# A change to a kernel

A Trainium2 kernel in Tile for eight cores. Each change is traced through the code before it is run; then its result is given, and at the end why.

## The inputs

From the reference program:

~~~python
D_MODEL = 1024
BATCH = 1
SEQ = 1024
DEPTH = 1
GRID_W = 64
CTX_LEN = 256
HEAD_DIM = 64
W_SC = D_MODEL // 4
W_NA = D_MODEL // 2
NA_HEADS = W_NA // HEAD_DIM
W_CF = D_MODEL // 4
D_MIX = W_SC + W_NA + W_CF
SC_K = 3
CF_K = 31
NA_ROWS = 8
NA_COLS = 16
NORM_EPS = 1e-6
LN_EPS = 1e-5
PROJ_SIZES = [W_SC] * 4 + [W_NA] * 4 + [W_CF] * 3
PROJ_SPLITS = [int(s) for s in np.cumsum(PROJ_SIZES)[:-1]]
D_PROJ = int(sum(PROJ_SIZES))
kernel_name = "hybrid_conv_natten_conformer_dit"
_first_inputs = setup_float32
_narrow_inputs = setup_float32
_drawn_inputs = setup_float32
def setup_float32(seed: int = 0) -> dict:
    key = jax.random.key(0)
    ks = jax.random.split(key, 16)
    f32 = jnp.float32
    nrm = lambda k, shape, s: (jax.random.normal(k, shape, f32) * s).astype(f32)
    return {
        "x": nrm(ks[0], (BATCH, SEQ, D_MODEL), 1.0),
        "c": nrm(ks[1], (BATCH, D_MODEL), 1.0),
        "ctx": nrm(ks[2], (BATCH, CTX_LEN, D_MODEL), 1.0),
        "c_ctx": nrm(ks[3], (D_MODEL,), 1.0),
        "norm_g": 1.0 + nrm(ks[4], (DEPTH, D_MODEL), 0.02),
        "w_ada": nrm(ks[5], (DEPTH, D_MODEL, 3 * D_MODEL), 0.5 * D_MODEL ** -0.5),
        "b_ada": nrm(ks[6], (DEPTH, 3 * D_MODEL), 0.02),
        "w_in": nrm(ks[7], (DEPTH, D_MODEL, D_PROJ), D_MODEL ** -0.5),
        "conv_sc": nrm(ks[8], (DEPTH, SC_K, W_SC), SC_K ** -0.5),
        "rpb": nrm(ks[9], (DEPTH, NA_HEADS, 2 * NA_ROWS - 1, 2 * NA_COLS - 1), 0.1),
        "conv_cf": nrm(ks[10], (DEPTH, CF_K, W_CF), CF_K ** -0.5),
        "conv_cf_b": nrm(ks[11], (DEPTH, W_CF), 0.02),
        "ln_cf_g": 1.0 + nrm(ks[12], (DEPTH, W_CF), 0.02),
        "ln_cf_b": nrm(ks[13], (DEPTH, W_CF), 0.02),
        "w_out": nrm(ks[14], (DEPTH, D_MIX, D_MODEL), D_MIX ** -0.5),
        "final_g": 1.0 + nrm(ks[15], (D_MODEL,), 0.02),
    }
def setup_float32(seed=0):
    import zlib
    import numpy as np
    out = dict(_first_inputs(seed))
    spreads = {}
    factors = {'ctx': 14.622,
     'norm_g': 8.0,
     'b_ada': 4.896,
     'rpb': 200.0,
     'conv_cf_b': 200.0,
     'ln_cf_g': 200.0,
     'ln_cf_b': 200.0,
     'final_g': 24.03,
     'c_ctx': 3.816,
     'conv_cf': 5.678}
    for name, (base, spread) in spreads.items():
        noise = np.random.default_rng([zlib.crc32(name.encode()), seed]).standard_normal(out[name].shape)
        drawn = base * np.exp(spread * noise) if base else spread * noise
        out[name] = __import__('jax').numpy.asarray(drawn.astype(out[name].dtype))
    for name, factor in factors.items():
        out[name] = (out[name] * factor).astype(out[name].dtype)
    return out
def setup_float32(seed=0):
    out = dict(_narrow_inputs(seed))
    wider = {'rpb': 12.0, 'ln_cf_g': 12.0, 'ln_cf_b': 10.6, 'final_g': 3.26}
    for name, times in wider.items():
        mean = out[name].mean()
        out[name] = (mean + times * (out[name] - mean)).astype(out[name].dtype)
    return out
def setup_float32(seed=0):
    import zlib
    import numpy as np
    out = dict(_drawn_inputs(seed))
    spreads = {}
    factors = {'ctx': 8.0, 'c_ctx': 8.0}
    for name, (base, spread) in spreads.items():
        noise = np.random.default_rng([zlib.crc32(name.encode()), seed]).standard_normal(out[name].shape)
        drawn = base * np.exp(spread * noise) if base else spread * noise
        out[name] = __import__('jax').numpy.asarray(drawn.astype(out[name].dtype))
    for name, factor in factors.items():
        out[name] = (out[name] * factor).astype(out[name].dtype)
    return out
def setup_inputs():
    return {k: jnp.asarray(v).astype(jnp.bfloat16) for k, v in setup_float32(0).items()}
~~~

## The kernel

This version passes the check below.

~~~python
import numpy as np
import concourse.bass as bass
from concourse import mybir
from concourse.masks import make_identity
from concourse.replica_groups import get_cc_xor_peer_info
BF = mybir.dt.bfloat16
FH = mybir.dt.float16
F32 = mybir.dt.float32
ACT = mybir.ActivationFunctionType
ALU = mybir.AluOpType
AX = mybir.AxisListType
ET = mybir.EngineType
G8 = [list(range(8))]
MESH = ("core_a", "core_b", "hbm")
NEG = -1.0e30
HS = 16.0
PAIRS = [
    (0, 0, 8, 7), (4, 0, 10, None), (8, 4, 10, None), (12, 8, 8, 3),
    (1, 0, 8, 6), (5, 1, 10, None), (9, 5, 10, None), (13, 8, 8, 2),
]
PADL = 64
ARMS = 512
def input_shard_spec():
    return {
        "x": (None, MESH, None),
        "ctx": (None, MESH, None),
        "w_ada": (None, None, MESH),
        "b_ada": (None, MESH),
        "rpb": (None, MESH, None, None),
        "conv_sc": (None, None, MESH),
        "conv_cf": (None, None, MESH),
        "conv_cf_b": (None, MESH),
    }
def _consts():
    c = np.zeros((128, 128 + 32 + 64 + 64), np.float32)
    for s in range(4):
        c[32 * s : 32 * s + 32, 32 * s : 32 * s + 32] = 1.0 / 256
        c[32 * s : 32 * s + 32, 128:160] = np.eye(32)
    for qc in range(64):
        cs = min(max(qc - 8, 0), 48)
        for a in range(2):
            c[64 * a + 63 - qc, 160 + cs : 160 + cs + 16] = 1.0
    c[:, 224:288] = (1.0 - c[:, 160:224]) * NEG
    return c
def kernel(tc, ins, outs):
    import ml_dtypes
    nc = tc.nc
    x, ctx, w_in, w_out = ins["x"][0], ins["ctx"][0], ins["w_in"][0], ins["w_out"][0]
    cst = nc.inline_tensor(_consts().astype(ml_dtypes.bfloat16), name="kconst")
    rpd = nc.dram_tensor("rpb_pad", [PADL + 465 + 111], BF)
    sb_cm = tc.sbuf_pool(name="sb", bufs=1)
    wk_cm = tc.sbuf_pool(name="wk", bufs=2)
    ps_cm = tc.psum_pool(name="ps", bufs=1)
    sched = tc.manual_schedule(engines={ET.PE, ET.DVE, ET.Activation, ET.Pool, ET.SP})
    with sb_cm as sb, wk_cm as wk, ps_cm as ps:
        sched.__enter__()
        def S_tile(name):
            return ps.tile([128, 1024], F32, name=name, tag="S", bufs=1)
        def PT_tile(name, shape, dt):
            return ps.tile(shape, dt, name=name, tag="PT", bufs=2)
        def Z_tile(name, shape, dt=F32):
            return ps.tile(shape, dt, name=name, tag="Z", bufs=2)
        def O_tile(name, shape, dt=F32):
            return ps.tile(shape, dt, name=name, tag="O", bufs=2)
        def T(name, shape, dt=F32):
            return sb.tile(shape, dt, name=name)
        dma = nc.sync.dma_start
        xb = T("xb", [128, 1024], BF)
        dma(out=xb[:], in_=x[:, :])
        ba = T("ba", [1, 384], BF)
        nc.scalar.dma_start(out=ba[:], in_=ins["b_ada"][:, :])
        ngr = T("ngr", [8, 128], BF)
        nc.scalar.dma_start(out=ngr[:], in_=ins["norm_g"][0].rearrange("(k p) -> k p", p=128))
        wa = T("wa", [128, 8, 384], BF)
        wav = ins["w_ada"][0].rearrange("(p k) n -> p k n", k=8)
        dma(out=wa[:, 0:4], in_=wav[:, 0:4, :])
        cc8 = T("cc8", [128, 2, 8], BF)
        dma(out=cc8[:, 0], in_=ins["c"][0].rearrange("(p k) -> p k", k=8))
        dma(out=cc8[:, 1], in_=ins["c_ctx"].rearrange("(p k) -> p k", k=8))
        dma(out=wa[:, 4:8], in_=wav[:, 4:8, :])
        pid = nc.sync.partition_id()
        wv = w_in.rearrange("(k p) n -> p k n", p=128)
        wna = T("wna", [128, 8, 4, 64], BF)
        wcf = T("wcf", [128, 8, 3, 32], BF)
        wsc = T("wsc", [128, 8, 4, 32], BF)
        off64, off32 = pid * 64, pid * 32
        def load_na(j, c0):
            dma(out=wna[:, :, j], in_=wv[:, :, c0 : c0 + 512][:, :, bass.ds(off64, 64)])
        def load_cf(j):
            dma(out=wcf[:, :, j], in_=wv[:, :, 3072 + 256 * j : 3328 + 256 * j][:, :, bass.ds(off32, 32)])
        def load_sc(j):
            dma(out=wsc[:, :, j], in_=wv[:, :, 256 * j : 256 * j + 256][:, :, bass.ds(off32, 32)])
        load_na(2, 1536)
        load_na(3, 2048)
        cb = T("cb", [32, 1024], BF)
        dma(out=cb[:], in_=ctx[:, :])
        zr = T("zr", [1, 128], BF)
        nc.vector.memset(zr[:], 0.0)
        warm = T("warm", [1, 2])
        nc.vector.memset(warm[:], 0.0)
        nc.scalar.activation(warm[:], warm[:], ACT.Tanh)
        idh = T("idh", [128, 128], FH)
        make_identity(nc, idh[:])
        mhalf = T("mhalf", [128, 4])
        nc.gpsimd.memset(mhalf[:], -0.5)
        twos = T("twos", [1, 2], BF)
        nc.gpsimd.memset(twos[:], 2.0)
        idf = T("idf", [32, 32])
        nc.gpsimd.tensor_copy(idf[:], idh[0:32, 0:32])
        identb = T("identb", [128, 128], BF)
        nc.gpsimd.tensor_copy(identb[:], idh[:])
        ident = identb[:]
        ecf = T("ecf", [128, 40])
        esc = T("esc", [128, 16])
        ucf = T("ucf", [128, 264], BF)
        usc = T("usc", [128, 258], BF)
        for t in (ecf, esc, ucf, usc):
            nc.vector.memset(t[:], 0.0)
        tb = T("tb", [128, 21, 64], BF)
        ti = T("ti", [128, 14, 64], BF)
        te = {b: T(f"te{b}", [128, 12, 64], BF) for b in (3, 6)}
        for t in (tb[:, 0:4], tb[:, 17:21], ti[:, 10:14], te[3][:, 8:12], te[6][:, 8:12]):
            nc.vector.memset(t, 0.0)
        kt = T("kt", [128, 1280], FH)
        qt = T("qt", [128, 2, 8, 64], FH)
        CH = ((0, 1), (1, 2), (3, 2), (5, 3))
        hot = Z_tile("hot", [128, 512])
        def warm_pe(n):
            for _ in range(n):
                nc.tensor.matmul(hot[:, 0:256], lhsT=ident, rhs=ucf[:, 0:256], start=True, stop=True)
        warm_pe(15)
        xts = [T(f"xt{h}", [128, n, 128], FH) for h, (_, n) in enumerate(CH)]
        xes = [T(f"xe{h}", [128, 8, n, 128], FH) for h, (_, n) in enumerate(CH)]
        me = T("me", [128, 8, 3, 2])
        xec = T("xec", [128, 8, 8, 32], FH)
        gx_cm = tc.collective(replica_groups=G8, shared_outs=[t[:] for t in xes] + [me[:], xec[:]], sems=6, alternate_barrier_sems=True)
        gx = gx_cm.__enter__()
        ss = T("ss", [128, 2])
        junk = T("junk", [128, 1024])
        nc.vector.scalar_tensor_tensor(
            junk[:, 512:1024], xb[:, 512:1024], 1.0 / 1024, xb[:, 512:1024], op0=ALU.mult, op1=ALU.mult,
            accum_out=ss[:, 1:2],
        )
        nc.scalar.activation(junk[:, 0:512], xb[:, 0:512], ACT.Square, scale=1.0 / 32, accum_out=ss[:, 0:1])
        ms = T("ms", [128, 1])
        nc.vector.tensor_scalar(ms[:], ss[:, 0:1], ss[:, 1:2], 1e-6, op0=ALU.add, op1=ALU.add)
        rstd = T("rstd", [128, 1])
        nc.gpsimd.tensor_tensor(rstd[:], ms[:], mhalf[:, 0:1], op=ALU.pow)
        tcc = T("tcc", [128, 16])
        c16 = cc8[:].rearrange("p i k -> p (i k)")
        nc.scalar.activation(tcc[:], c16, ACT.Tanh, scale=0.5)
        cs = T("cs", [128, 2, 8], BF)
        nc.vector.scalar_tensor_tensor(cs[:].rearrange("p i k -> p (i k)"), tcc[:], 1.0, c16, op0=ALU.add, op1=ALU.mult)
        ssc = T("ssc", [32, 1])
        junk2 = T("junk2", [32, 1024])
        xn = T("xn", [128, 1024], FH)
        txs = []
        nc.vector.tensor_scalar(xn[:, 0:512], xb[:, 0:512], rstd[:], None, op0=ALU.mult)
        nc.scalar.mul(xn[:, 512:1024], xb[:, 512:1024], rstd[:])
        rps = O_tile("rps", [128, 8], BF)
        nc.tensor.transpose(rps[:], ngr[:, :], ident[0:8, 0:8])
        ng = T("ng", [128, 8])
        nc.vector.tensor_scalar(ng[:], rps[:], 1.0 / HS, None, op0=ALU.mult)
        mps = S_tile("mps")
        mps2 = Z_tile("mps2", [128, 512])
        mout = [mps[:, 0:2], mps[:, 512:514], mps2[:, 0:2]]
        def mod_mm(k0, k1):
            for k in range(k0, k1):
                for j in range(3):
                    nc.tensor.matmul(
                        mout[j], lhsT=wa[:, k, 128 * j : 128 * j + 128], rhs=cs[:, :, k], start=k == 0, stop=False
                    )
        m = T("m", [128, 3, 2])
        mod_mm(0, 4)
        for h, (k0, n) in enumerate(CH):
            txs.append((PT_tile, O_tile)[h % 2](f"tx{h}", [128, n, 128], FH))
            for k in range(n):
                nc.tensor.transpose(txs[h][:, k], xn[:, 128 * (k0 + k) : 128 * (k0 + k) + 128], idh[:])
            (nc.scalar.copy if h % 2 else nc.vector.tensor_copy)(xts[h][:], txs[h][:])
            if h == 1:
                mod_mm(4, 8)
                for j in range(3):
                    nc.tensor.matmul(mout[j], lhsT=ba[:, 128 * j : 128 * j + 128], rhs=twos[:], start=False, stop=True)
                for j in range(3):
                    nc.vector.tensor_scalar(m[:, j], mout[j], 0.5, None, op0=ALU.mult)
        nc.vector.tensor_copy(wna[:, 0, 0:2, 0:1], m[:, 0:1].rearrange("p a b -> p b a"))
        load_na(1, 1024)
        load_na(0, 2560)
        rpo = rpd[:].rearrange("(o n) -> o n", o=1)
        dma(out=rpo[:, 0:PADL], in_=zr[:, 0:PADL])
        dma(out=rpo[:, PADL + 465 :], in_=zr[:, 0:111])
        dma(out=rpo[:, PADL : PADL + 465], in_=ins["rpb"][0].rearrange("h a b -> h (a b)"))
        cvr = T("cvr", [36, 32], BF)
        dma(out=cvr[0:31, :], in_=ins["conv_cf"][0])
        dma(out=cvr[31:34, :], in_=ins["conv_sc"][0])
        dma(out=cvr[34:35, :], in_=ins["conv_cf_b"][:, :])
        lnr = T("lnr", [16, 32], BF)
        dma(out=lnr[0:8, :], in_=ins["ln_cf_g"][0].rearrange("(r c) -> r c", c=32))
        dma(out=lnr[8:16, :], in_=ins["ln_cf_b"][0].rearrange("(r c) -> r c", c=32))
        load_cf(1)
        load_cf(0)
        kc = T("kc", [128, 288], BF)
        dma(out=kc[:], in_=cst[:, :])
        bones, dm, m01, mneg = kc[:, 0:128], kc[:, 128:160], kc[:, 160:224], kc[:, 224:288]
        traw = T("traw", [128, 13, 64], BF)
        for a in range(2):
            off = rpd[:].offset + PADL + 15 - 63 + 31 * (2 - 2 * a)
            dma(
                out=traw[64 * a : 64 * a + 64],
                in_=bass.AP(tensor=rpd[:].tensor, offset=off, ap=[[1, 64], [31, 13], [1, 64]]),
            )
        load_cf(2)
        for j in (2, 0, 3, 1):
            load_sc(j)
        nc.scalar.activation(junk2[:], cb[:], ACT.Square, scale=1.0 / 32, accum_out=ssc[:])
        rstc = T("rstc", [32, 1])
        cn = T("cn", [32, 1024], FH)
        tcx = PT_tile("tcx", [128, 8, 32], FH)
        xtc = T("xtc", [128, 8, 32], FH)
        def send(h):
            gx.remote_dma_broadcast_einops(xes[h][:], xts[h][:], remote_sem=gx.sems[h], repeat="R p k t -> S p R k t")
        send(0)
        gx.remote_dma_broadcast_einops(me[:], m[:], remote_sem=gx.sems[5], repeat="R p j i -> S p R j i")
        send(1)
        warm_pe(14)
        gx.wait_inc(gx.sems[0], 16, acquire=[xes[0][:]])
        gx.wait_inc(gx.sems[5], 16, acquire=[me[:]])
        mev = me[:].rearrange("p r j i -> p (r j) i")
        av = T("av", [128, 8, 2])
        nc.vector.scalar_tensor_tensor(
            av[:], mev[:, 8:16], 1.0, ng[:].unsqueeze(2).broadcast_to([128, 8, 2]), op0=ALU.add, op1=ALU.mult
        )
        shv = T("shv", [128, 8, 2])
        nc.vector.tensor_scalar(shv[:], mev[:, 0:8], 1.0 / HS, None, op0=ALU.mult)
        ht = T("ht", [128, 8, 1024], FH)
        hc = T("hc", [128, 8, 256], FH)
        kvp = S_tile("kvp")
        gqp = [PT_tile(f"gqp{n}", [128, 512], F32) for n in range(2)]
        wkv = lambda k: wna[:, k, 2:4].rearrange("p a b -> p (a b)")
        wgq = lambda k: wna[:, k, 0:2].rearrange("p a b -> p (a b)")
        CK = [(h, k) for h, (_, n) in enumerate(CH) for k in range(n)]
        def mod_x(k):
            nc.vector.tensor_scalar(
                ht[:, k].rearrange("p (r t) -> p r t", r=8), xes[CK[k][0]][:, :, CK[k][1]],
                av[:, k, 0:1], shv[:, k, 0:1], op0=ALU.mult, op1=ALU.add,
            )
        def mod_c(k):
            o, i = hc[:, k].rearrange("p (r t) -> p r t", r=8), xec[:, :, k]
            if k % 2:
                nc.scalar.activation(o, i, ACT.Identity, bias=shv[:, k, 1:2], scale=av[:, k, 1:2])
            else:
                nc.vector.tensor_scalar(o, i, av[:, k, 1:2], shv[:, k, 1:2], op0=ALU.mult, op1=ALU.add)
        def proj(out, w, k):
            for n in range(2):
                nc.tensor.matmul(
                    out[n], lhsT=w(k), rhs=ht[:, k, 512 * n : 512 * n + 512],
                    start=k == 0, stop=k == 7,
                )
        kvs = [kvp[:, 0:512], kvp[:, 512:1024]]
        def wait_x(h):
            gx.wait_inc(gx.sems[h], 16, acquire=[xes[h][:]])
        def kv(k):
            mod_x(k)
            proj(kvs, wkv, k)
        def gq(k):
            proj([g[:] for g in gqp], wgq, k)
        kv(0)
        nc.vector.tensor_scalar(ssc[:], ssc[:], 1e-6, None, op0=ALU.add)
        nc.gpsimd.tensor_tensor(rstc[:], ssc[:], mhalf[0:32, 0:1], op=ALU.pow)
        send(2)
        send(3)
        wait_x(1)
        kv(1)
        kv(2)
        gcol = T("gcol", [128, 8], FH)
        nc.vector.tensor_copy(gcol[:], mev[:, 16:24, 0])
        nc.vector.tensor_scalar(cn[:], cb[:], rstc[:], None, op0=ALU.mult)
        gps = [Z_tile("gps0", [128, 512]), Z_tile("gps1", [128, 512])]
        gbc = T("gbc", [128, 1024], BF)
        for k in range(8):
            nc.tensor.matmul(
                gps[k // 4][:, 128 * (k % 4) : 128 * (k % 4) + 128],
                lhsT=gcol[:, k : k + 1].broadcast_to([128, 128]), rhs=idh[:], start=True, stop=True,
            )
        for n in range(2):
            nc.scalar.copy(gbc[:, 512 * n : 512 * n + 512], gps[n][:])
        for k in range(8):
            nc.tensor.transpose(tcx[:, k], cn[:, 128 * k : 128 * k + 128], idh[0:32, 0:32])
        nc.vector.tensor_copy(xtc[:], tcx[:])
        gx.remote_dma_broadcast_einops(xec[:], xtc[:], remote_sem=gx.sems[4], repeat="R p k t -> S p R k t")
        for k in range(3):
            gq(k)
        wait_x(2)
        for k in range(3, 5):
            kv(k)
            gq(k)
        cvp = O_tile("cvp", [32, 64], BF)
        nc.tensor.transpose(cvp[:, 0:35], cvr[0:35, :], ident[0:35, 0:35])
        nc.tensor.transpose(cvp[:, 48:64], lnr[:], ident[0:16, 0:16])
        cvs = T("cvs", [32, 64])
        nc.scalar.copy(cvs[:, 0:35], cvp[:, 0:35])
        nc.scalar.copy(cvs[:, 48:64], cvp[:, 48:64])
        lns = cvs[:, 48:64]
        wait_x(3)
        for k in range(5, 8):
            kv(k)
        gx.wait_inc(gx.sems[4], 16, acquire=[xec[:]])
        gx_cm.__exit__(None, None, None)
        nc.gpsimd.memset(kt[64:128, :], 0.0)
        nc.gpsimd.memset(qt[64:128], 0.0)
        pairf = T("pairf", [128, 128])
        for n in range(2):
            nc.gpsimd.tensor_tensor(pairf[:, 64 * n : 64 * n + 64], idh[:, 0:64], idh[:, 64:128], op=ALU.add)
        for k in range(8):
            mod_c(k)
        cfb = T("cfb", [128, 1])
        lngb = T("lngb", [128, 16])
        for k in range(5, 8):
            gq(k)
        ckv = O_tile("ckv", [128, 256])
        for k in range(8):
            nc.tensor.matmul(ckv[:], lhsT=wkv(k), rhs=hc[:, k], start=k == 0, stop=k == 7)
        wo = T("wo", [128, 8, 1024], BF)
        nc.gpsimd.tensor_copy(wo[:, 0:8:2, 0:1], xec[:, 0, 0:4, 0:1])
        for j0, r0 in ((6, 768), (4, 0), (0, 256), (2, 512)):
            dma(out=wo[:, j0 : j0 + 2], in_=w_out[r0 : r0 + 256, :].rearrange("(j p) n -> p j n", p=128))
        fgb = T("fgb", [128, 512], BF)
        for n in range(2):
            dma(
                out=fgb[64 * n : 64 * n + 64],
                in_=ins["final_g"][512 * n : 512 * n + 512].rearrange("(o n) -> o n", o=1).broadcast_to([64, 512]),
            )
        def scale_wo(eng, j):
            eng.tensor_tensor(wo[:, j], wo[:, j], gbc[:], op=ALU.mult)
        vt = T("vt", [64, 1280], BF)
        tg = T("tg", [64, 1024])
        g2 = T("g2", [64, 1024])
        for s in range(4):
            q = slice(32 * s, 32 * s + 32)
            nc.vector.tensor_scalar(ecf[q, 4 - s : 35 - s], cvs[:, 0:31], 0.5 * HS, None, op0=ALU.mult)
        nc.vector.tensor_scalar(kt[0:64, 0:1024], kvp[0:64, :], HS / 4, None, op0=ALU.mult)
        nc.scalar.mul(vt[:, 0:1024], kvp[64:128, :], HS)
        for n, eng in ((0, nc.vector.tensor_scalar), (1, None)):
            o = qt[0:64, :, 4 * n : 4 * n + 4]
            i = gqp[n][64:128, :].rearrange("p (s h c) -> p h s c", h=2, c=64)[:, :, :, ::-1]
            if n:
                nc.scalar.mul(o, i, HS / 2)
            else:
                nc.vector.tensor_scalar(o, i, HS / 2, None, op0=ALU.mult)
        for n in range(2):
            nc.scalar.activation(tg[:, 512 * n : 512 * n + 512], gqp[n][0:64, :], ACT.Tanh, scale=0.5 * HS)
        nc.vector.tensor_scalar(kt[0:64, 1024:1280], ckv[0:64, :], HS / 4, None, op0=ALU.mult)
        nc.scalar.mul(vt[:, 1024:1280], ckv[64:128, :], HS)
        nc.vector.tensor_tensor(tb[:, 4:17], traw[:], m01.unsqueeze(1).broadcast_to([128, 13, 64]), op=ALU.mult)
        nc.vector.tensor_tensor(tb[:, 4:17], tb[:, 4:17], mneg.unsqueeze(1).broadcast_to([128, 13, 64]), op=ALU.add)
        wcv = T("wcv", [128, 9, 4, 32], BF)
        wcs = T("wcs", [128, 3, 4, 32], BF)
        for mm in range(4):
            i0 = 4 * (-4) - mm + 15 + 4
            nc.gpsimd.tensor_tensor(
                wcv[:, :, mm], dm.unsqueeze(1).broadcast_to([128, 9, 32]),
                ecf[:, i0 : i0 + 33 : 4].unsqueeze(2).broadcast_to([128, 9, 32]), op=ALU.mult,
            )
        nc.gpsimd.tensor_copy(ti[:, 0:10], tb[:, 5:15])
        nc.gpsimd.memset(ti[0:64, 8:10], NEG)
        nc.gpsimd.memset(ti[64:128, 0:2], NEG)
        for s in range(4):
            q = slice(32 * s, 32 * s + 32)
            nc.gpsimd.tensor_copy(cfb[q, :], cvs[:, 34:35])
        for s in range(4):
            q = slice(32 * s, 32 * s + 32)
            nc.gpsimd.tensor_scalar(esc[q, 6 - s : 9 - s], cvs[:, 31:34], 0.5 * HS, None, op0=ALU.mult)
            nc.gpsimd.tensor_copy(lngb[q, :], lns)
        for b in (3, 6):
            nc.gpsimd.tensor_copy(te[b][:, 0:8], tb[:, b + 2 : b + 10])
        for mm in range(4):
            i1 = 4 * (-1) - mm + 1 + 6
            nc.gpsimd.tensor_tensor(
                wcs[:, :, mm], dm.unsqueeze(1).broadcast_to([128, 3, 32]),
                esc[:, i1 : i1 + 9 : 4].unsqueeze(2).broadcast_to([128, 3, 32]), op=ALU.mult,
            )
        va = T("va", [128, 10, 64], BF)
        vo = T("vo", [128, 7, 64], BF)
        def v_transposes():
            vps = O_tile("vps", [128, 10, 64], BF)
            for b in range(10):
                nc.tensor.transpose(vps[:, b], vt[:, 128 * b : 128 * b + 128], ident[0:64, 0:64])
            nc.vector.tensor_copy(va[:], vps[:])
        def v_transposes_odd():
            vps = O_tile("vpo", [128, 7, 64], BF)
            for b in range(7):
                nc.tensor.transpose(vps[:, b], vt[:, 128 * b + 64 : 128 * b + 192], ident[0:64, 0:64])
            nc.scalar.copy(vo[:], vps[:])
        def phase_proj(out, w, k):
            hv = ht[:, k].rearrange("p (t s) -> p s t", s=4)
            for s in range(4):
                nc.tensor.matmul(
                    out[32 * s : 32 * s + 32, :], lhsT=w[:, k], rhs=hv[:, s],
                    start=k == 0, stop=k == 7, tile_position=(0, 32 * s),
                )
        def phase_all(out, w):
            for k in range(8):
                phase_proj(out, w, k)
        yms = [T(f"ym{h}", [64, 8, 64], BF) for h in range(2)]
        g2v = g2[:].rearrange("p (s h c) -> p h s c", h=2, c=64)
        st = {}
        def A1(p):
            r1, us, nr, base = PAIRS[p]
            nw = nr * 64
            W = nw + 256
            sp = S_tile(f"s{p}")
            h, s0 = r1 % 2, r1 // 2
            ql = qt[:, h, s0 : s0 + 2].rearrange("p a c -> p (a c)")
            kw, kx = kt[:, 64 * us : 64 * us + nw], kt[:, 1024:1280]
            parts = [(0, kx), (256, kw)] if base == 2 else [(0, kw), (nw, kx)]
            for c0, rhs in parts:
                n0, n1 = 0, rhs.shape[1]
                while n0 < n1:
                    n = min(n1 - n0, 512 - (c0 + n0) % 512)
                    nc.tensor.matmul(sp[:, c0 + n0 : c0 + n0 + n], lhsT=ql, rhs=rhs[:, n0 : n0 + n], start=True, stop=True)
                    n0 += n
            bias = {None: ti[:], 7: tb[:, 9:21], 2: tb[:, 0:12]}.get(base, te.get(base, ti)[:])
            st[p] = dict(sp=sp, W=W, bias=bias.rearrange("p a b -> p (a b)"))
        def A2(p):
            sp, W = st[p]["sp"], st[p]["W"]
            nm = wk.tile([128, 1], F32, name="nm")
            sx = wk.tile([128, 896], F32, name="sx")
            nc.vector.tensor_tensor_reduce(
                sx[:, 0:W], sp[:, 0:W], st[p]["bias"], scale=-1.0, scalar=3.0e38, op0=ALU.add, op1=ALU.min, accum_out=nm[:]
            )
            st[p].update(nm=nm, sx=sx)
        def A3(p):
            nm, sx, W = st[p]["nm"], st[p]["sx"], st[p]["W"]
            pb = wk.tile([128, 896], BF, name="pb", bufs=3)
            sm = wk.tile([128, 1], F32, name="sm", bufs=3)
            nc.scalar.activation(pb[:, 0:W], sx[:, 0:W], ACT.Exp, bias=nm[:], scale=-1.0, accum_out=sm[:])
            st[p].update(pb=pb, sm=sm)
        def A(p):
            A1(p)
            A2(p)
            A3(p)
        def B(p):
            pb, nb = st[p]["pb"], st[p]["W"] // 128
            pp = PT_tile(f"pp{p}", [128, 7, 128], BF)
            pt = wk.tile([128, 7, 128], BF, name="pt")
            for b in range(nb):
                nc.tensor.transpose(pp[:, b], pb[:, 128 * b : 128 * b + 128], ident)
            (nc.vector.tensor_copy if p == 6 else nc.scalar.copy)(pt[:, 0:nb], pp[:, 0:nb])
            st[p]["pt"] = pt
        def C(p):
            r1, us, nr, base = PAIRS[p]
            pt = st[p]["pt"]
            vals = [(vo if us % 2 else va)[:, us // 2 + b] for b in range(nr // 2)]
            vctx = [va[:, 8], va[:, 9]]
            vals = vctx + vals if base == 2 else vals + vctx
            op = O_tile(f"o{p}", [128, 512])
            for b, v in enumerate(vals):
                nc.tensor.matmul(op[:, 0:64], lhsT=pt[:, b], rhs=v, start=b == 0, stop=b == len(vals) - 1)
            rs = wk.tile([128, 1], F32, name="rs")
            nc.vector.reciprocal(rs[:], st[p]["sm"][:])
            yn = wk.tile([128, 64], BF, name="yn")
            nc.vector.tensor_scalar(yn[:], op[:, 0:64], rs[:], 0.5 * HS, op0=ALU.mult, op1=ALU.mult)
            st[p]["yn"] = yn
        def D(p):
            h, s0 = PAIRS[p][0] % 2, PAIRS[p][0] // 2
            yt = O_tile(f"yt{p}", [64, 2, 64], BF)
            nc.tensor.transpose(yt[:].rearrange("p a c -> p (a c)"), st[p]["yn"][:], ident)
            nc.vector.tensor_tensor(yms[h][:, s0 : s0 + 2], yt[:, :, ::-1], g2v[:, h, s0 : s0 + 2], op=ALU.mult)
        zq = Z_tile("zq", [128, 256])
        phase_all(zq[:], wcf[:, :, 1])
        tq = T("tq", [128, 256])
        nc.scalar.activation(tq[:], zq[:], ACT.Tanh, scale=0.5 * HS)
        A(0)
        nc.vector.scalar_tensor_tensor(
            g2[:, 0:512], tg[:, 0:512], 1.0, gqp[0][0:64, :], op0=ALU.add, op1=ALU.mult
        )
        zp = Z_tile("zp", [128, 256])
        phase_all(zp[:], wcf[:, :, 0])
        nc.vector.scalar_tensor_tensor(ucf[:, 4:260], tq[:], 1.0, zp[:], op0=ALU.add, op1=ALU.mult)
        v_transposes()
        v_transposes_odd()
        nc.vector.scalar_tensor_tensor(
            g2[:, 512:1024], tg[:, 512:1024], 1.0, gqp[1][0:64, :], op0=ALU.add, op1=ALU.mult
        )
        A1(1)
        zg = Z_tile("zg", [128, 256])
        phase_all(zg[:], wcf[:, :, 2])
        tgc = T("tgc", [128, 256])
        nc.scalar.activation(tgc[:], zg[:], ACT.Tanh, scale=0.5 * HS)
        A2(1)
        A3(1)
        ug = T("ug", [128, 8, 2, 32], BF)
        uge = T("uge", [128, 8, 2, 32], BF)
        B(0)
        A(2)
        zcf = Z_tile("zcf", [128, 256])
        for o in range(9):
            nc.tensor.matmul(
                zcf[:], lhsT=wcv[:, o].rearrange("p a b -> p (a b)"), rhs=ucf[:, o : o + 256],
                start=o == 0, stop=o == 8,
            )
        nc.vector.scalar_tensor_tensor(
            ug[:, :, 1], tgc[:].rearrange("p (r t) -> p r t", r=8), 1.0,
            zg[:].rearrange("p (r t) -> p r t", r=8), op0=ALU.add, op1=ALU.mult,
        )
        nc.vector.tensor_scalar(
            ug[:, :, 0], zcf[:].rearrange("p (r t) -> p r t", r=8), cfb[:], None, op0=ALU.add
        )
        scale_wo(nc.gpsimd, 4)
        scale_wo(nc.gpsimd, 5)
        scale_wo(nc.gpsimd, 0)
        scale_wo(nc.gpsimd, 1)
        with tc.collective(replica_groups=G8, shared_outs=[uge[:]], sems=1) as cc:
            (s0,) = cc.sems
            cc.remote_dma_broadcast_einops(uge[:], ug[:], remote_sem=s0, rearrange="R p S j t -> S p R j t")
            cc.wait_inc(s0, 16, acquire=[uge[:]])
        U, GG = uge[:, :, 0], uge[:, :, 1]
        def bc8(t):
            return t.unsqueeze(1).broadcast_to([128, 8, 32])
        def relay(dst, src, t, scale):
            t = t.rearrange("p (j t s) -> p j t s", j=2, s=4)
            for s in range(4):
                for i in range(4):
                    nc.tensor.matmul(
                        t[32 * i : 32 * i + 32, :, :, s], lhsT=ident[:, 32 * s : 32 * s + 32], rhs=src[:, i : i + 5 : 4],
                        start=True, stop=True, tile_position=(0, 32 * i),
                    )
            nc.scalar.mul(dst, t.rearrange("p j t s -> p (j t s)"), scale)
        C(0)
        B(1)
        A(3)
        D(0)
        zc = Z_tile("zc", [128, 256])
        phase_all(zc[:], wsc[:, :, 2])
        csb = T("csb", [128, 256])
        nc.scalar.mul(csb[:], zc[:], HS)
        scale_wo(nc.vector, 6)
        C(1)
        B(2)
        mu = O_tile("mu", [128, 32])
        for r in range(8):
            nc.tensor.matmul(mu[:], lhsT=bones, rhs=U[:, r], start=r == 0, stop=r == 7)
        uc = T("uc", [128, 8, 32])
        nc.vector.tensor_tensor(uc[:], U, bc8(mu[:]), op=ALU.subtract)
        sq = T("sq", [128, 8, 32], BF)
        nc.scalar.activation(sq[:], uc[:], ACT.Square)
        A(4)
        D(1)
        zh = Z_tile("zh", [128, 256])
        phase_all(zh[:], wsc[:, :, 0])
        C(2)
        B(3)
        nc.vector.tensor_tensor(usc[:, 1:257], csb[:], zh[:], op=ALU.mult)
        var = O_tile("var", [32, 4])
        for r in range(8):
            nc.tensor.matmul(var[:], lhsT=sq[:, r], rhs=kc[:, 0:128:32], start=r == 0, stop=r == 7)
        ve = T("ve", [32, 4])
        nc.vector.tensor_scalar(ve[:], var[:], 1e-5, None, op0=ALU.add)
        lr = T("lr", [32, 4])
        nc.gpsimd.tensor_tensor(lr[:], ve[:], mhalf[0:32, 0:4], op=ALU.pow)
        lrx = T("lrx", [32, 4, 32])
        nc.gpsimd.tensor_copy(lrx[:], lr[:].unsqueeze(2).broadcast_to([32, 4, 32]))
        A1(5)
        scale_wo(nc.vector, 7)
        A2(5)
        A3(5)
        D(2)
        zgs = Z_tile("zgs", [128, 256])
        phase_all(zgs[:], wsc[:, :, 3])
        tgs = T("tgs", [128, 256])
        nc.scalar.activation(tgs[:], zgs[:], ACT.Tanh, scale=0.5 * HS)
        C(3)
        lrb = O_tile("lrb", [128, 32])
        nc.tensor.matmul(lrb[:], lhsT=lrx[:].rearrange("p a b -> p (a b)"), rhs=idf[:], start=True, stop=True)
        un = T("un", [128, 8, 32])
        nc.vector.tensor_tensor(un[:], uc[:], bc8(lrb[:]), op=ALU.mult)
        bg = T("bg", [128, 256])
        nc.vector.scalar_tensor_tensor(bg[:], tgs[:], 1.0, zgs[:], op0=ALU.add, op1=ALU.mult)
        nc.gpsimd.tensor_tensor(un[:], un[:], lngb[:, 0:8].unsqueeze(2).broadcast_to([128, 8, 32]), op=ALU.mult)
        nc.gpsimd.tensor_tensor(un[:], un[:], lngb[:, 8:16].unsqueeze(2).broadcast_to([128, 8, 32]), op=ALU.add)
        unq = T("unq", [128, 8, 32])
        nc.gpsimd.tensor_tensor(unq[:], un[:], GG, op=ALU.mult)
        B(4)
        D(3)
        A1(6)
        tn = T("tn", [128, 8, 32])
        nc.scalar.activation(tn[:], un[:], ACT.Tanh, scale=0.5)
        A2(6)
        A3(6)
        yzs = [T(f"yz{h}", [128, 8, 64], BF) for h in range(2)]
        with tc.collective(replica_groups=G8, shared_outs=[yzs[0][0:64]], sems=1) as cc:
            (s0,) = cc.sems
            cc.remote_dma_broadcast_einops(yzs[0][0:64], yms[0][:], remote_sem=s0, rearrange="R p S t -> S p R t")
            cc.wait_inc(s0, 16, acquire=[yzs[0][0:64]])
        scale_wo(nc.gpsimd, 2)
        scale_wo(nc.gpsimd, 3)
        zb = Z_tile("zb", [128, 256])
        phase_all(zb[:], wsc[:, :, 1])
        C(4)
        A1(7)
        A2(7)
        B(5)
        A3(7)
        yse = T("yse", [128, 8, 32], BF)
        ysc = T("ysc", [128, 8, 32], BF)
        ycf = T("ycf", [128, 8, 32], BF)
        ycx = T("ycx", [128, 2, 128], BF)
        ysx = T("ysx", [128, 2, 128], BF)
        ops = [None, None]
        def oresid(h):
            ops[h] = Z_tile(f"ops{h}", [128, 512])[:]
            for n in range(2):
                nc.tensor.matmul(
                    ops[h][64 * n : 64 * n + 64, :], lhsT=ident[:, 64 * h : 64 * h + 64],
                    rhs=xb[:, 512 * n : 512 * n + 512], start=True, stop=False, tile_position=(0, 64 * n),
                )
        def oproj(h, j, lhsT, stop=False):
            for n in range(2):
                nc.tensor.matmul(
                    ops[h][64 * n : 64 * n + 64, :], lhsT=lhsT, rhs=wo[:, j, 512 * n : 512 * n + 512],
                    start=False, stop=stop, tile_position=(0, 64 * n),
                )
        def ona(h, j0, j1, stop=False):
            for j in range(j0, j1):
                oproj(h, j, yzs[h][:, 2 * j], stop=stop and j == j1 - 1)
        def ocf(h, stop=False):
            for j in range(2):
                oproj(h, 6 + j, ycx[:, j, 64 * h : 64 * h + 64], stop=stop and j == 1)
        def osc(h, stop=False):
            for j in range(2):
                oproj(h, 4 + j, ysx[:, j, 64 * h : 64 * h + 64], stop=stop and j == 1)
        fss = [T(f"fs{h}", [128, 4]) for h in range(2)]
        rfs = [T(f"rf{h}", [128, 512]) for h in range(2)]
        oes = [T(f"oe{h}", [128, 8, 512], BF) for h in range(2)]
        obs = [t[:, 0] for t in oes]
        def norm1(h):
            fs = fss[h]
            nc.scalar.activation(junk[:, 0:512], ops[h], ACT.Square, scale=1.0 / 32, accum_out=fs[:, 0:1])
        def norm2(h):
            fs = fss[h]
            tot = O_tile(f"tot{h}", [128, 1])
            nc.tensor.matmul(tot[:], lhsT=pairf[:], rhs=fs[:, 0:1], start=True, stop=True)
            nc.vector.tensor_scalar(fs[:, 1:2], tot[:], 1e-6, None, op0=ALU.add)
            nc.vector.tensor_tensor(rfs[h][:], ops[h], fgb[:], op=ALU.mult)
            nc.gpsimd.tensor_tensor(fs[:, 2:3], fs[:, 1:2], mhalf[:, 0:1], op=ALU.pow)
        def norm3(h):
            nc.vector.tensor_scalar(obs[h], rfs[h][:], fss[h][:, 2:3], None, op0=ALU.mult)
        yo = outs[0][0].rearrange("(r h t) d -> t h r d", h=2, t=64)
        def gather(cc, h):
            sems = cc.sems[3 * h : 3 * h + 3]
            for arm in tc.SwitchCoreId([ET.Pool, ET.SP] + [ET.Activation] * h, n=ARMS):
                rank = arm.logical % 8
                peers = [
                    get_cc_xor_peer_info(arm.logical ^ rank ^ r, r, node_id_4=arm.node_id_4) if r else None
                    for r in range(8)
                ]
                def store(r0, r1, n):
                    (nc.scalar if h * n else nc.sync).dma_start(
                        out=yo[:, h, r0:r1, 512 * n : 512 * n + 512], in_=oes[h][64 * n : 64 * n + 64, r0:r1]
                    )
                if rank == 0:
                    if h == 0:
                        cc.wait_entry_barrier(synchronizes=[oes[0][:, 1:8], oes[1][:, 1:8]])
                    for n in range(2):
                        store(0, 1, n)
                    incs = [bin(v.peer_dma_mask).count("1") if v else 0 for v in peers]
                    cc.wait_inc(sems[2], sum(incs[1:4]), acquire=[oes[h][:, 1:4]])
                    for n in range(2):
                        store(1, 4, n)
                    for n in range(2):
                        cc.wait_inc(sems[n], sum(incs[4:8]), acquire=[oes[h][64 * n : 64 * n + 64, 4:8]])
                        store(4, 8, n)
                else:
                    to = peers[rank]
                    for n in range(2) if rank >= 4 else (2,):
                        q = slice(64 * n, 64 * n + 64) if n < 2 else slice(0, 128)
                        cc.remote_dma(
                            oes[h][q, rank], oes[h][q, 0], remote_sem=sems[n],
                            pid=to.peer_pid, routing_id=to.peer_routing_id, dma_engine_mask=to.peer_dma_mask,
                        )
        bg2 = T("bg2", [128, 256])
        nc.vector.scalar_tensor_tensor(bg2[:], bg[:], HS * HS, zb[:], op0=ALU.mult, op1=ALU.mult)
        zcv = Z_tile("zcv", [128, 256])
        for o in range(3):
            nc.tensor.matmul(
                zcv[:], lhsT=wcs[:, o].rearrange("p a b -> p (a b)"), rhs=usc[:, o : o + 256], start=o == 0, stop=o == 2
            )
        B(6)
        C(5)
        nc.vector.tensor_tensor(ysc[:].rearrange("p r t -> p (r t)"), bg2[:], zcv[:], op=ALU.mult)
        with tc.collective(replica_groups=G8, shared_outs=[yzs[1][0:64], yse[:]], sems=2) as cc:
            cc.remote_dma_broadcast_einops(yse[:], ysc[:], remote_sem=cc.sems[1], rearrange="R p S t -> S p R t")
            cc.wait_inc(cc.sems[1], 16, acquire=[yse[:]])
            nc.scalar.copy(yzs[0][64:128, 0:8:2], yzs[0][0:64, 1:8:2])
            oresid(0)
            D(4)
            B(7)
            nc.vector.scalar_tensor_tensor(ycf[:], tn[:], 1.0, unq[:], op0=ALU.add, op1=ALU.mult)
            C(6)
            D(5)
            relay(ycx[:].rearrange("p j t -> p (j t)"), ycf, PT_tile("rcf", [128, 256], F32)[:], 0.25 * HS)
            ona(0, 0, 2)
            C(7)
            D(6)
            relay(ysx[:].rearrange("p j t -> p (j t)"), yse, PT_tile("rsc", [128, 256], F32)[:], 1.0)
            D(7)
            cc.remote_dma_broadcast_einops(yzs[1][0:64], yms[1][:], remote_sem=cc.sems[0], rearrange="R p S t -> S p R t")
            cc.wait_inc(cc.sems[0], 16, acquire=[yzs[1][0:64]])
        ocf(0)
        ona(0, 2, 4)
        osc(0, True)
        norm1(0)
        oresid(1)
        nc.vector.tensor_copy(yzs[1][64:128, 0:8:2], yzs[1][0:64, 1:8:2])
        ocf(1)
        with tc.collective(
            replica_groups=G8, shared_outs=[oes[0][:, 1:8], oes[1][:, 1:8]], sems=6, alternate_barrier_sems=True
        ) as cc:
            norm2(0)
            osc(1)
            norm3(0)
            gather(cc, 0)
            ona(1, 0, 4, True)
            norm1(1)
            norm2(1)
            norm3(1)
            gather(cc, 1)
        sched.__exit__(None, None, None)
~~~

## The check

Each version is built for the chip and then run in the instruction-level simulator with its race detector on. The run must end, and the outputs must be finite and agree with the reference within bounds. A version can fail by a data race, a semaphore race, a deadlock, NaN or inf, wrong values, a read of memory that it has not written, or a refusal by the build. The simulator fills memory that was never written with NaN and refuses most reads of bytes that still belong to an earlier tile. Tile gives a tile its slot at its first write; tiles of one tag take their slots in the order in which the code first writes them, while other ready work may be reordered; a deadlock over slots is found when the kernel is built. The race detector takes semaphore waits and drains, with what follows from them, as order. Queue order serves between TensorE's matmuls and transposes, except in the row-tile case below; on another engine it does not order a compute instruction's write after an earlier compute instruction's read, whatever the distance. It also counts as data races, when nothing orders them, two engines on one PSUM bank and 32-partition quadrant, reads included; two matmuls from different row tiles of one tiling mode into one bank and quadrant; and two Pool instructions in which different Q7 cores both read or both write the same 16 partitions, the cores being counted from each operand's start partition. A wait on an engine's compute instruction covers its earlier compute instructions. Most reads of SBUF or PSUM bytes last written under another tensor's name are refused, padding included.

## Change 1, to the kernel above

~~~diff
--- before.py
+++ after.py
@@ -67,10 +67,6 @@
         dma = nc.sync.dma_start
         xb = T("xb", [128, 1024], BF)
         dma(out=xb[:], in_=x[:, :])
-        ba = T("ba", [1, 384], BF)
-        nc.scalar.dma_start(out=ba[:], in_=ins["b_ada"][:, :])
-        ngr = T("ngr", [8, 128], BF)
-        nc.scalar.dma_start(out=ngr[:], in_=ins["norm_g"][0].rearrange("(k p) -> k p", p=128))
         wa = T("wa", [128, 8, 384], BF)
         wav = ins["w_ada"][0].rearrange("(p k) n -> p k n", k=8)
         dma(out=wa[:, 0:4], in_=wav[:, 0:4, :])
@@ -78,26 +74,28 @@
         dma(out=cc8[:, 0], in_=ins["c"][0].rearrange("(p k) -> p k", k=8))
         dma(out=cc8[:, 1], in_=ins["c_ctx"].rearrange("(p k) -> p k", k=8))
         dma(out=wa[:, 4:8], in_=wav[:, 4:8, :])
-        pid = nc.sync.partition_id()
         wv = w_in.rearrange("(k p) n -> p k n", p=128)
         wna = T("wna", [128, 8, 4, 64], BF)
         wcf = T("wcf", [128, 8, 3, 32], BF)
         wsc = T("wsc", [128, 8, 4, 32], BF)
+        ba = T("ba", [1, 384], BF)
+        dma(out=ba[:], in_=ins["b_ada"][:, :])
+        ngr = T("ngr", [8, 128], BF)
+        dma(out=ngr[:], in_=ins["norm_g"][0].rearrange("(k p) -> k p", p=128))
+        pid = nc.sync.partition_id()
         off64, off32 = pid * 64, pid * 32
-        def load_na(j, c0):
+        def load_na(j, c0, dma=dma, off64=off64):
             dma(out=wna[:, :, j], in_=wv[:, :, c0 : c0 + 512][:, :, bass.ds(off64, 64)])
         def load_cf(j):
             dma(out=wcf[:, :, j], in_=wv[:, :, 3072 + 256 * j : 3328 + 256 * j][:, :, bass.ds(off32, 32)])
         def load_sc(j):
             dma(out=wsc[:, :, j], in_=wv[:, :, 256 * j : 256 * j + 256][:, :, bass.ds(off32, 32)])
-        load_na(2, 1536)
-        load_na(3, 2048)
         cb = T("cb", [32, 1024], BF)
-        dma(out=cb[:], in_=ctx[:, :])
         zr = T("zr", [1, 128], BF)
         nc.vector.memset(zr[:], 0.0)
         warm = T("warm", [1, 2])
         nc.vector.memset(warm[:], 0.0)
+        pid_act = nc.scalar.partition_id()
         nc.scalar.activation(warm[:], warm[:], ACT.Tanh)
         idh = T("idh", [128, 128], FH)
         make_identity(nc, idh[:])
@@ -123,6 +121,10 @@
             nc.vector.memset(t, 0.0)
         kt = T("kt", [128, 1280], FH)
         qt = T("qt", [128, 2, 8, 64], FH)
+        nc.vector.memset(kt[64:128, :], 0.0)
+        nc.vector.memset(wna[:, 0, 2:4, 0:1], 0.0)
+        load_na(2, 1536, nc.scalar.dma_start, pid_act * 64)
+        load_na(3, 2048, nc.scalar.dma_start, pid_act * 64)
         CH = ((0, 1), (1, 2), (3, 2), (5, 3))
         hot = Z_tile("hot", [128, 512])
         def warm_pe(n):
@@ -186,6 +188,7 @@
         nc.vector.tensor_copy(wna[:, 0, 0:2, 0:1], m[:, 0:1].rearrange("p a b -> p b a"))
         load_na(1, 1024)
         load_na(0, 2560)
+        dma(out=cb[:], in_=ctx[:, :])
         rpo = rpd[:].rearrange("(o n) -> o n", o=1)
         dma(out=rpo[:, 0:PADL], in_=zr[:, 0:PADL])
         dma(out=rpo[:, PADL + 465 :], in_=zr[:, 0:111])
@@ -265,15 +268,15 @@
         def gq(k):
             proj([g[:] for g in gqp], wgq, k)
         kv(0)
-        nc.vector.tensor_scalar(ssc[:], ssc[:], 1e-6, None, op0=ALU.add)
-        nc.gpsimd.tensor_tensor(rstc[:], ssc[:], mhalf[0:32, 0:1], op=ALU.pow)
+        wait_x(1)
         send(2)
         send(3)
-        wait_x(1)
         kv(1)
         kv(2)
         gcol = T("gcol", [128, 8], FH)
         nc.vector.tensor_copy(gcol[:], mev[:, 16:24, 0])
+        nc.vector.tensor_scalar(ssc[:], ssc[:], 1e-6, None, op0=ALU.add)
+        nc.gpsimd.tensor_tensor(rstc[:], ssc[:], mhalf[0:32, 0:1], op=ALU.pow)
         nc.vector.tensor_scalar(cn[:], cb[:], rstc[:], None, op0=ALU.mult)
         gps = [Z_tile("gps0", [128, 512]), Z_tile("gps1", [128, 512])]
         gbc = T("gbc", [128, 1024], BF)
@@ -284,15 +287,17 @@
             )
         for n in range(2):
             nc.scalar.copy(gbc[:, 512 * n : 512 * n + 512], gps[n][:])
+        for k in range(3):
+            gq(k)
         for k in range(8):
             nc.tensor.transpose(tcx[:, k], cn[:, 128 * k : 128 * k + 128], idh[0:32, 0:32])
+        wait_x(2)
+        mod_x(3)
+        mod_x(4)
         nc.vector.tensor_copy(xtc[:], tcx[:])
         gx.remote_dma_broadcast_einops(xec[:], xtc[:], remote_sem=gx.sems[4], repeat="R p k t -> S p R k t")
-        for k in range(3):
-            gq(k)
-        wait_x(2)
         for k in range(3, 5):
-            kv(k)
+            proj(kvs, wkv, k)
             gq(k)
         cvp = O_tile("cvp", [32, 64], BF)
         nc.tensor.transpose(cvp[:, 0:35], cvr[0:35, :], ident[0:35, 0:35])
@@ -306,7 +311,6 @@
             kv(k)
         gx.wait_inc(gx.sems[4], 16, acquire=[xec[:]])
         gx_cm.__exit__(None, None, None)
-        nc.gpsimd.memset(kt[64:128, :], 0.0)
         nc.gpsimd.memset(qt[64:128], 0.0)
         pairf = T("pairf", [128, 128])
         for n in range(2):
@@ -361,9 +365,6 @@
                 wcv[:, :, mm], dm.unsqueeze(1).broadcast_to([128, 9, 32]),
                 ecf[:, i0 : i0 + 33 : 4].unsqueeze(2).broadcast_to([128, 9, 32]), op=ALU.mult,
             )
-        nc.gpsimd.tensor_copy(ti[:, 0:10], tb[:, 5:15])
-        nc.gpsimd.memset(ti[0:64, 8:10], NEG)
-        nc.gpsimd.memset(ti[64:128, 0:2], NEG)
         for s in range(4):
             q = slice(32 * s, 32 * s + 32)
             nc.gpsimd.tensor_copy(cfb[q, :], cvs[:, 34:35])
@@ -371,6 +372,9 @@
             q = slice(32 * s, 32 * s + 32)
             nc.gpsimd.tensor_scalar(esc[q, 6 - s : 9 - s], cvs[:, 31:34], 0.5 * HS, None, op0=ALU.mult)
             nc.gpsimd.tensor_copy(lngb[q, :], lns)
+        nc.gpsimd.tensor_copy(ti[:, 0:10], tb[:, 5:15])
+        nc.gpsimd.memset(ti[0:64, 8:10], NEG)
+        nc.gpsimd.memset(ti[64:128, 0:2], NEG)
         for b in (3, 6):
             nc.gpsimd.tensor_copy(te[b][:, 0:8], tb[:, b + 2 : b + 10])
         for mm in range(4):
~~~

### Trace

1. Hunks, in the diff's order.
 - `ba` and `ngr` move from the ACT DMA queue to the SP queue, after `wa[:, 4:8]`. `pid` is read after them.
 - `load_na` gains the parameters `dma` and `off64`. The early `load_na(2)`, `load_na(3)` and the `cb` load leave their places.
 - `pid_act = nc.scalar.partition_id()` is new.
 - DVE memsets of `kt[64:128, :]` and `wna[:, 0, 2:4, 0:1]` are added, followed by `load_na(2)` and `load_na(3)` on the ACT queue.
 - The `cb` load now follows `load_na(0, 2560)`.
 - `wait_x(1)` precedes `send(2)` and `send(3)`. The `ssc` add and the `rstc` pow move behind `gcol`.
 - `gq(0..2)` now precede the eight `tcx` transposes. `wait_x(2)`, `mod_x(3)` and `mod_x(4)` precede the `xtc` copy. The loop over 3 and 4 calls `proj(kvs, wkv, k)`.
 - The Pool memset of `kt[64:128]` goes.
 - The three Pool instructions on `ti` move behind the `esc`/`lngb` loop.

2. `ba` and `ngr`. Both are loaded before their first readers, `nc.tensor.transpose(rps[:], ngr[:, :], ...)` and the `ba` matmuls. Names and shapes, [1, 384] and [8, 128], are unchanged. SP is an HWDGE issuer, so both copies are legal there. Tile supplies the completion wait for each reader.

3. Weight loads on ACT. `wna[:, 0, 2:4, 0:1]` is zeroed by DVE at [128, 2, 1]. Then `load_na(2, 1536, nc.scalar.dma_start, pid_act * 64)` writes `wna[:, :, 2]`, all 8 × 64 elements, and `load_na(3, ...)` writes `wna[:, :, 3]`. Could a zero survive in column 0? Each DMA covers its whole plane and is written after the memset in code, so the overlapping write is a tracked dependency and the DMA lands last. The offset register comes from the ACT engine, the same engine that issues the DMA. `load_cf` and `load_sc` still use SP with `pid`.

4. `kt` and `cb`. `kt[64:128]` is zeroed by DVE before anything else touches it; later writes hit `kt[0:64, ...]`, disjoint partitions. The removed Pool memset was the only other writer of that half, so A1 still reads written zeros. `cb` is loaded before the `junk2` Square in code. Its SP predecessors `load_na(1)` and `load_na(0)` wait for the copy of `m`, which rests on `mod_mm` alone and on no remote data.

5. Sends and waits. Can `wait_x(1)` ahead of `send(2)` form a cross-core cycle? Each core issues `send(0)`, the `me` send and `send(1)` before any wait, and `sems[1]` is filled by `send(1)` only. `wait_x(2)` needs peers' `send(2)`, which they issue after only `wait_x(1)`. The `xec` send comes after `wait_x(2)` and before the wait on `sems[4]`. This order is acyclic among cores.

6. PSUM tag PT, with `bufs=2`. Banks: S takes 2, PT 2, Z 2 and O 2, eight in all, so PT has exactly two one-bank slots. `txs.append((PT_tile, O_tile)[h % 2](...))` gives PT to tx0 and tx2. These are read by the copies into `xts[0]` and `xts[2]` and then free.
 Before the change the next first writes were `tcx`, then `gqp0`, then `gqp1`. `tcx` took the first slot and `gqp0` the second, while `gqp1` waited for `nc.vector.tensor_copy(xtc[:], tcx[:])`. That copy needs only the transposes, which stood earlier on PE, so `gqp1` got its slot.

7. The same tag after the change. `for k in range(3): gq(k)` now runs first. `gq(0)` calls `proj([g[:] for g in gqp], wgq, 0)`, whose first matmul writes `gqp0` and whose second writes `gqp1`. Slots count from the first write, so the earlier `tcx = PT_tile(...)` call reserves nothing. After `gq(0)`, `gqp0` and `gqp1` hold both PT slots. The next first write under this tag is `nc.tensor.transpose(tcx[:, k], ...)`, a third tile.

8. When does a slot come free? `gqp0` is last read by `nc.vector.scalar_tensor_tensor(g2[:, 0:512], tg[:, 0:512], 1.0, gqp[0][0:64, :], ...)` after `A(0)`, and `gqp1` by the matching line for `g2[:, 512:1024]`. Their accumulation closes at `stop=k == 7`, in `gq(7)`, after `for k in range(5, 8): gq(k)`. Every one of these lines stands after the `tcx` transposes. So `tcx` waits for readers of `gqp0`, those readers wait for `gq(7)`, and `gq(7)` stands behind the transposes on PE.

9. Could reordering rescue it? `tc.manual_schedule` names PE, DVE, Activation, Pool and SP, the engines concerned; its code is not printed. The data also blocks in the printed order: `xtc` feeds the `xec` send, the wait on `sems[4]`, then `hc`, `ckv` and `kt[0:64, 1024:1280]`, which `A1(0)` reads before the `g2` line. A scheduler free to hoist `gq(3..7)` and both `g2` reads ahead of the transposes would escape, since those values do not need `tcx`. Yet that means moving DVE and ACT work past the `xtc` copy and the whole score block `A(0)` on engines under manual order, which the code gives no reason to expect.

10. Remaining places. `mod_x(3)` and `mod_x(4)` follow `wait_x(2)`, which acquires `xes[2]`, and CK maps k = 3, 4 to h = 2, so the reads are covered; `proj(kvs, wkv, k)` then uses `ht[:, k]` once per k, as `kv(k)` did. The `rstc` pow still precedes the `cn` scaling. On Pool, `ti` is still copied from `tb[:, 5:15]` before its two memsets, and these overlapping writes stay tracked. The neighbours `lngb` and `te` are other tensors, and `wcs` still follows the `esc` writes it reads.

11. Weighing. The data movement and semaphore changes close. The swap of `gq(0..2)` with the `tcx` transposes leaves two PT slots held by tiles whose release lies behind the third tile's first write. It is met while slots are assigned, before any value is computed, and it depends on no timing. The forecast is a slot deadlock found when the kernel is built.

Verdict before the run: it deadlocks (chance of passing: 4 in 100).

### Result

The version deadlocked.

~~~text
concourse.bass_interp.DeadlockException: Deadlock detected!
Tile tcx_295 (needed by I-361, InstMatmult from kernel.py::293) is waiting for a slot of tag 'PT' of pool 'ps' (bufs=2); all of that tag's slots are held by gqp0_323, gqp1_324.
If the tiles on a line above must be live at the same time, raise bufs= for their tag or give some of them another tag.
Core 0, ins I-362, InstMatmult from kernel.py::293 deadlocked waiting for instruction I-361, InstMatmult from kernel.py::293 to start in instruction I-362
Core 0, ins I-363, InstMatmult from kernel.py::293 deadlocked waiting for instruction I-362, InstMatmult from kernel.py::293 to start in instruction I-363
Core 0, ins I-365, InstMatmult from kernel.py::293 deadlocked waiting for instruction I-364, InstMatmult from kernels/tile_own_8
~~~

## Trying a fix

Steps 7 and 8 found the fault: the message's `tcx_295` is the third PT tile, and `gqp0_323` and `gqp1_324` hold both slots of `bufs=2`. I-361 to I-365 are the matmuls it names; the last line is cut. An O slot for `tcx` keeps the new order.

~~~diff
--- before.py
+++ after.py
@@ -219,5 +219,5 @@
         rstc = T("rstc", [32, 1])
         cn = T("cn", [32, 1024], FH)
-        tcx = PT_tile("tcx", [128, 8, 32], FH)
+        tcx = O_tile("tcx", [128, 8, 32], FH)
         xtc = T("xtc", [128, 8, 32], FH)
         def send(h):
~~~

The O tiles `rps`, `tx1` and `tx3` have their readers before the `tcx` transposes. `cvp` takes the other slot and `ckv` needs only the `xtc` copy or the `cvs` copies, which stand ahead of it. `tcx` needs 512 bytes per partition, so it fits one bank and PSUM stays at eight. The main risk is a hidden fault in the moved loads or sends; their dependencies look closed. Chance of passing: 88 in 100.

The patched version passed the check.

The run confirms that the slot deadlock is gone and that no second fault shows in the simulator; the patched version was not run on a chip. The patch cures the fault and keeps every reorder of the change. It gives up some room in tag `O`, which `tcx` now shares with `cvp` and `ckv`. The code shows another place: `gq(0)` to `gq(2)` back behind the transposes, which would undo that hunk.

## Why change 1 failed

Tag `PT` has `bufs=2`, and a tile takes its slot at its first write, not at the `PT_tile` call; this is among the check's stated rules. Before the change the eight transposes came first on PE, and the `xtc` copy, which needs no `gq`, freed the slot for the last `PT` tile of the three.

On a chip. The build stops while the instructions are being ordered, so no program exists and nothing reaches a chip.

The trace in hindsight. The forecast was right, and steps 7 and 8 decided it.

Step 4 is false in "rests on `mod_mm` alone": `m` also needs the three `ba` matmuls, which carry `stop=True`. No remote data is involved even so.

Step 5 is false in "which they issue after only `wait_x(1)`": `wait_inc` here only declares a count, and `send(2)` does not access `xes[1]`, so `wait_x(1)` does not hold `send(2)`.

Step 9 rested partly on a guess, since the manual scheduler's code is not printed; the result settles that nothing hoisted `gq(7)` and the `g2` reads past the transposes. The patched version keeps every hunk of change 1 and differs only in the tag of `tcx`, so its pass supports steps 3 and 10 and the rest of step 4 in the simulator, though no run tested a hunk alone.

To carry over. When matmuls are moved ahead of a transpose whose tile shares a PSUM tag, count that tag's tiles by first write and find the last read that frees each slot. If each of those reads needs an instruction that stands behind the transpose on a manually ordered engine, as the `g2` lines need `gq(7)`, the order closes a circle.
